# A change to a kernel

A Trainium2 kernel in raw Bass. Each change is traced through the code before it is run; then its result is given, and at the end why.

## The inputs

From the reference program:

~~~python
D_MODEL = 2048
BATCH = 1
SEQ = 256
DEPTH = 1
DEC_BATCH = 8
DEC_SEQ = 1
PAST_LEN = 2048
PAGE_SIZE = 128
CONV_WIDTH = D_MODEL // 2
RET_WIDTH = D_MODEL - CONV_WIDTH
RET_HEADS = 8
RET_HEAD_DIM = RET_WIDTH // RET_HEADS
CONV_K = 3
RET_CHUNK = 128
ROPE_BASE = 10000.0
IN_WIDTH = 3 * CONV_WIDTH + 4 * RET_WIDTH
PEER_HEADS = 8
PEER_NKEYS = 128
PEER_N = PEER_NKEYS * PEER_NKEYS
PEER_QDIM = 256
PEER_HALF = PEER_QDIM // 2
PEER_TOPK = 16
PEER_TOKEN_BLOCK = 128
EPS = 1e-6
GN_EPS = 1e-5
kernel_name = "hymba_conv_retention_peer_step"
_drawn_inputs = setup_inputs
def setup_inputs(seed: int = 0) -> dict:
    key = jax.random.key(seed)
    ks = jax.random.split(key, 16)
    f32 = jnp.float32
    nrm = lambda k, s, sc: jax.random.normal(k, s, f32) * sc
    return {
        'x_prompt': nrm(ks[0], (BATCH, SEQ, D_MODEL), 1.0),
        'x_sample': nrm(ks[1], (DEC_BATCH, DEC_SEQ, D_MODEL), 1.0),
        'state_conv': nrm(ks[2], (DEPTH, DEC_BATCH, CONV_K - 1, CONV_WIDTH), 1.0),
        'state_ret': nrm(ks[3], (DEPTH, DEC_BATCH, RET_HEADS, RET_HEAD_DIM, RET_HEAD_DIM), 1.0),
        'norm_mix_g': 1.0 + nrm(ks[4], (DEPTH, D_MODEL), 0.02),
        'w_in': nrm(ks[5], (DEPTH, D_MODEL, IN_WIDTH), D_MODEL ** -0.5),
        'conv_w': nrm(ks[6], (DEPTH, CONV_K, CONV_WIDTH), CONV_K ** -0.5),
        'ret_gn_g': 1.0 + nrm(ks[7], (DEPTH, RET_WIDTH), 0.02),
        'ret_gn_b': nrm(ks[8], (DEPTH, RET_WIDTH), 0.02),
        'w_out': nrm(ks[9], (DEPTH, D_MODEL, D_MODEL), D_MODEL ** -0.5),
        'norm_ffn_g': 1.0 + nrm(ks[10], (DEPTH, D_MODEL), 0.02),
        'peer_w_q': nrm(ks[11], (DEPTH, D_MODEL, PEER_HEADS * PEER_QDIM), D_MODEL ** -0.5),
        'peer_sub_keys': nrm(ks[12], (DEPTH, PEER_HEADS, 2, PEER_NKEYS, PEER_HALF), PEER_HALF ** -0.5),
        'peer_u': nrm(ks[13], (DEPTH, PEER_N, D_MODEL), D_MODEL ** -0.5),
        'peer_v': nrm(ks[14], (DEPTH, PEER_N, D_MODEL), PEER_HEADS ** -0.5),
        'norm_final_g': 1.0 + nrm(ks[15], (D_MODEL,), 0.02),
    }
def setup_inputs(seed=0):
    import zlib
    import numpy as np
    out = dict(_drawn_inputs(seed))
    spreads = {}
    factors = {'ret_gn_g': 11.877, 'ret_gn_b': 12.096, 'norm_final_g': 20.664, 'norm_ffn_g': 12.939}
    for name, (base, spread) in spreads.items():
        noise = np.random.default_rng([zlib.crc32(name.encode()), seed]).standard_normal(out[name].shape)
        drawn = base * np.exp(spread * noise) if base else spread * noise
        out[name] = __import__('jax').numpy.asarray(drawn.astype(out[name].dtype))
    for name, factor in factors.items():
        out[name] = (out[name] * factor).astype(out[name].dtype)
    return out
~~~

## The kernel

This version passes the check below. Parts that the changes do not touch are left out, as marked.

~~~python
from contextlib import ExitStack, contextmanager
import numpy as np
import concourse.bass as bass
from concourse import mybir
F32 = mybir.dt.float32
F32R = mybir.dt.float32r
U32 = mybir.dt.uint32
BF16 = mybir.dt.bfloat16
ALU = mybir.AluOpType
ACT = mybir.ActivationFunctionType
AX = mybir.AxisListType
P = 128
D = 2048
NPROMPT, NSAMPLE = 256, 8
T = NPROMPT + NSAMPLE
CH = D // P
HEADS = 8
# ... lines 18 to 20 left out
SETS = 2 * HEADS
# ... lines 22 to 26 left out
BANKS = 4
# ... lines 28 to 42 left out
T_HEADS, T_CONV, T_OUT, T_Q = 4 * HEADS, 3 * HEADS, CH, SETS
W_CONV = T_HEADS
W_OUT = W_CONV + T_CONV
W_Q = W_OUT + T_OUT
# ... lines 47 to 55 left out
assert W_CONV == BANKS * HEADS and W_CONV % (2 * BANKS) == 0
FREED_U0 = (T_HEADS + T_CONV) // BANKS
FREED_MAIN = FREED_U0 + LEAD * GROUP // BANKS
FREED_TAIL = FREED_MAIN + MIXED * OUTS_ROUND // BANKS
# ... lines 60 to 90 left out
def layout_consts():
    at = 0
    for name, n in (("ones", P), ("ident", P), ("iota", P), ("cosq", T), ("sinq", T), ("cosk", T), ("sink", T),
                    ("decay", HEADS * P), ("xi", HEADS * P), ("zeta", HEADS), ("gchunk", HEADS),
# ... lines 95 to 100 left out
def shape_constants():
# ... lines 102 to 125 left out
    put("zeta", np.exp((P - 1.0 - i[:, None]) * log_g[None, :]))
# ... lines 127 to 130 left out
class Chain:
    def __init__(self, eng, sem):
        self.eng, self.sem, self.base, self.k = eng, sem, 0, 0
    def did(self, ins):
        ins.then_inc(self.sem, 1)
        self.k += 1
# ... lines 137 to 139 left out
    def fori(self, lo, hi, per):
        base, k = self.base, self.k
        with self.eng.Fori(lo, hi) as i:
            self.base, self.k = base + k + (i - lo) * per, 0
            yield i
            assert self.k == per, f"{self.k} chained instructions in the loop's body, not {per}"
        self.base, self.k = base, k + (hi - lo) * per
def build(nc, halves, xT, conv_state, ret_state, norm_mix, conv_w, gn_g, gn_b, norm_ffn, keysT, norm_fin,
          consts, out_yT, out_conv, out_pret, out_sret):
    with ExitStack() as ctx:
        def sb(name, shape, dt=F32, scope=ctx):
            return scope.enter_context(nc.sbuf_tensor(name, shape, dt))
        def sem(name):
            return ctx.enter_context(nc.semaphore(name))
# ... lines 154 to 156 left out
        xhi = sb("xhi", [P, CH, T], F32R)
        xlo = sb("xlo", [P, CH, T], F32R)
# ... lines 159 to 181 left out
        v_tok = sb("v_tok", [P, 2, P], F32, mix)
        k_tok = sb("k_tok", [P, 2, P], F32, mix)
# ... lines 184 to 198 left out
        silu = sb("silu", [P, T], F32, mix)
# ... lines 200 to 207 left out
        yv = sb("yv", [P, T], F32, mix)
# ... lines 209 to 282 left out
        bank = [ctx.enter_context(nc.psum_tensor(f"bank{b}", [P, 512], F32)) for b in range(8)]
        ones, ident, iota = (keep[:, CONSTS[n][0]:sum(CONSTS[n])] for n in ("ones", "ident", "iota"))
        def table(name):
            a, n = CONSTS[name]
            return tables[:, a - KEEP:a - KEEP + n]
# ... lines 288 to 291 left out
        bank_free = [sem(f"bank_free{b}") for b in range(BANKS)]
# ... lines 293 to 309 left out
        root_ready = sem("root_ready")
        norm_ready = sem("norm_ready")
        swap_ready = sem("swap_ready")
        rot_ready = sem("rot_ready")
        values_saved = sem("values_saved")
        values_in = sem("values_in")
        outer_ready = sem("outer_ready")
        state2_ready = sem("state2_ready")
        turned = sem("turned")
        tok_ready = sem("tok_ready")
        att_ready = sem("att_ready")
        st_done = sem("st_done")
        s1_ready = sem("s1_ready")
        snew_ready = sem("snew_ready")
        s_part1 = sem("s_part1")
        s_rest1 = sem("s_rest1")
        s_part2 = sem("s_part2")
        s_parts_ready = sem("s_parts_ready")
        q_parts_ready = sem("q_parts_ready")
        os_ready = sem("os_ready")
        st_stored = sem("st_stored")
        s_in = sem("s_in")
        o_done = sem("o_done")
        o_ready = sem("o_ready")
        mean_done = sem("mean_done")
# ... lines 335 to 340 stand in the diff
        sc_done = sem("sc_done")
        sc_ready = sem("sc_ready")
        top_done = sem("top_done")
        packed_in = sem("packed_in")
        packed_done = sem("packed_done")
        unpacked_in = sem("unpacked_in")
        gate_shift = sem("gate_shift")
        gate_exp = sem("gate_exp")
        picks_ready = sem("picks_ready")
        picks_turned = sem("picks_turned")
        gb_ready = sem("gb_ready")
        gb_used = sem("gb_used")
        gb_out = sem("gb_out")
        gates_stored = [sem(f"gates_stored{i}") for i in range(2)]
        first_gates = [sem(f"first_gates{i}") for i in range(2)]
        gates_in = [sem(f"gates_in{i}") for i in range(2)]
        gt_ready = sem("gt_ready")
        wh_ready = sem("wh_ready")
        w_ready = sem("w_ready")
        y_scaled = sem("y_scaled")
        y_out = sem("y_out")
        stored = sem("stored")
        conv_stored = sem("conv_stored")
        dve_step = sem("dve_step")
        block = ctx.enter_context(nc.Block())
        def steps_of(h):
            if not isinstance(h, int):
                return True, True, True
            return h < HEADS, 1 <= h <= HEADS, h >= 2
        def y_turn(c):
# ... lines 371 to 376 stand in the diff
            return bass.ds((g % LEAD) * GROUP + k, 1)
        def stage_of(b):
            return b % 2 if b < BLOCKS else 0
        def stored_of(b, i):
            return sum(stage_of(n) == i for n in range(b))
        def wait_gates(eng, half):
            for i in range(2):
                eng.wait_ge(gates_stored[i], 16 * stored_of((half + 1) * BLOCKS, i))
        def expanded(buf):
            if buf is None:
                return wexp_hi, wexp_lo
            return xhi[:, buf * GROUP:(buf + 1) * GROUP], xlo[:, buf * GROUP:(buf + 1) * GROUP]
        def u_tile(g):
            return W_U0 if isinstance(g, int) and g == 0 else W_MAIN + (g - 1) * TILES_ROUND
        def v_tile(g):
            last = isinstance(g, int) and g == GROUPS - 1
            return W_MAIN + g * TILES_ROUND + (0 if last else GROUP)
        @block.sync
        def _(sp):
            def x_block(c):
                sp.dma_start(acc[:, 4 * c:4 * c + 4, :], xT[:, 4 * c:4 * c + 4, :]).then_inc(x_in[c], 16)
            def first_half(s):
                sp.dma_start(raw[:, s], halves[s]).then_inc(raw_full[s], 16)
            sp.dma_start(gains[:, 0, :], norm_mix).then_inc(gain_in, 16)
# ... lines 401 to 438 left out
        def _(pool):
# ... lines 440 to 450 left out
            def head(h, last):
# ... lines 452 to 456 left out
                pool.dma_start(vs_all[:].rearrange("p e b -> p (e b)"),
                               values.rearrange("e b -> (e b)").unsqueeze(0).to_broadcast([P, P * NSAMPLE]))\
# ... lines 459 to 467 left out
            pool.wait_ge(y_ready, 2 * HEADS)
# ... lines 469 to 495 left out
        def _(act):
            def hi_half(r, off):
                s = off % RING
                act.wait_ge(raw_full[s], 16 * (r + off // RING + 1))
                if not (isinstance(r, int) and RING * r + off < RING):
                    act.wait_ge(half_used, RING * r + off - (RING - 1))
                nc.scalar.copy(whi[:, s], raw[:, s]).then_inc(hi_done, 1)
            def ahead(r, k):
                hi_half(r, 2 * k + 2)
                hi_half(r, 2 * k + 3)
            def tile_done(r, k):
                act.wait_ge(half_used, RING * r + 2 * k + 2)
            def squares_of(c, n, src):
                if not (isinstance(n, int) and n < CH + 2):
                    act.wait_ge(sq_used, n - 1)
                nc.scalar.activation(pair[:, c % 2], src, ACT.Square).then_inc(sq_ready, 1)
            def root(n):
                act.wait_ge(ms_ready, n - 1)
                nc.scalar.activation(rstd, meansq, ACT.Abs_reciprocal_sqrt).then_inc(root_ready, 1)
            def root_of_sum(n):
                act.wait_ge(sum_done, n)
                nc.scalar.activation(rstd, bank[7][:, 0:T], ACT.Abs_reciprocal_sqrt, scale=1.0 / D)\
                    .then_inc(root_ready, 1)
            def load_root(n):
                nc.scalar.activation(warm[:, n + 1:n + 2], warm[:, 0:1], ACT.Abs_reciprocal_sqrt)
            def state_part(p, n):
                sem_, of, done = ((snew_ready, s_new, s_part1), (s_rest1, s_rest, s_part2))[n]
                for t in range(2):
# ... lines 524 to 529 stand in the diff
            def times_gains(i, c):
                nc.scalar.activation(xghi[:, c, :], acc[:, c, :], ACT.Identity, scale=gains[:, i, c:c + 1])\
                    .then_inc(xh_ready, 1)
            act.wait_ge(warm_set, 1)
            load_root(0)
            act.wait_ge(gain_in, 16)
            for c in range(CH):
                if c % 4 == 0:
                    act.wait_ge(x_in[c // 4], 16)
                times_gains(0, c)
                if c == 3:
                    hi_half(0, 0)
                if c == 11:
                    hi_half(0, 1)
            def first_squares():
                hi_half(0, 2)
                hi_half(0, 3)
                for c in range(CH):
                    if c >= SQ_RING + 2:
                        act.wait_ge(sq_used, c - SQ_RING + 1)
                    place = squares[:, c % SQ_RING] if c > 1 else pair[:, c]
                    nc.scalar.activation(place, acc[:, c, :], ACT.Square).then_inc(sq_ready, 1)
                    if c == HALF - 1:
                        hi_half(0, 4)
                for off in (5, 6):
                    hi_half(0, off)
                root_of_sum(1)
                hi_half(0, 7)
                ahead(0, 3)
            def head(h):
                r, first = h * 2, isinstance(h, int) and h == 0
                tiles, att, norm = steps_of(h)
                if first:
                    first_squares()
                elif loads_tiles(h):
# ... lines 565 to 572 stand in the diff
                    hi_half(r, 4)
                if att:
                    state_part(h - 1, 0)
                if loads_tiles(h) and not first:
                    hi_half(r, 5)
                if att:
                    act.wait_ge(st_done, h)
                    nc.scalar.copy(state1[:], bank[7][:, 0:P]).then_inc(s1_ready, 1)
                    state_part(h - 1, 1)
                if tiles:
                    tile_done(r, 1)
                    if not first:
                        act.wait_ge(rot_ready, h * 2)
                    swap(1)
                if loads_tiles(h) and not first:
                    ahead(r, 2)
                if att:
                    act.wait_ge(o_done, h)
                    nc.scalar.copy(oT[:, 0:NPROMPT], bank[6][:, 0:NPROMPT]).then_inc(o_ready, 1)
                if tiles:
                    tile_done(r, 2)
# ... lines 594 to 605 stand in the diff
            with act.Fori(2, HEADS) as h:
                head(h)
            head(HEADS)
# ... lines 609 to 616 stand in the diff
                ahead(r0, c)
                act.wait_ge(x1_ready, c + 1)
                squares_of(c, CH + c, acc[:, c, :])
                times_gains(1, c)
            samp_sets = samp.rearrange("p h c k -> p (h c) k")
            def scores_out(j, b):
                act.wait_ge(sc_done, j + 1)
                if not isinstance(j, int) or j >= 2:
                    act.wait_ge(top_done, j - 1)
                if isinstance(j, int) and j == 0:
                    act.wait_ge(r_tok_ready, 1)
                for t in range(2):
                    nc.scalar.activation(sc[:, b, t], bank[4 + b][:, t * NK:(t + 1) * NK], ACT.Identity,
                                         scale=r_tok[:, t:t + 1])
                nc.scalar.activation(samp_sets[0:NSAMPLE, bass.ds(j, 1)],
                                     bank[4 + b][0:NSAMPLE, 2 * NK:3 * NK].unsqueeze(1), ACT.Identity,
                                     scale=r_tok[0:NSAMPLE, 2:3]).then_inc(sc_ready, 1)
            r0 = W_Q // 2
            act.wait_ge(keys_in, 32)
            def query_tiles(i):
                for k in range(4):
                    ahead(r0 + i * 2, k)
                    first = isinstance(i, int) and i == 0
                    if first and k == 0:
                        root_of_sum(2)
                    tile_done(r0 + i * 2, k)
                    if not (first and k < 2):
                        act.wait_ge(sc_done, i * 4 + k - 1)
                    nc.scalar.copy(qs[:, k % 2], bank[k][:, 0:T]).then_inc(q_ready, 1)
# ... lines 646 to 648 left out
                    nc.scalar.copy(xhi[:, bass.ds(i * 4 + k, 1), :], pair[:, k % 2].unsqueeze(1)).then_inc(x2h_ready, 1)
# ... lines 650 to 653 left out
            def gelu_out(r, k, g):
                tile_done(r, k)
                b = k % BANKS
                nc.scalar.activation(hid[:, slot_of(g, k)], bank[b][:, 0:T].unsqueeze(1), ACT.Gelu)\
                    .then_inc(bank_free[b], 1)
            def stage_out(n):
# ... lines 660 to 664 left out
                nc.scalar.copy(stages[i][:, :, t0:t0 + GB], bank[4 + n % 2][:].rearrange("p (t a) -> p a t", t=GB))\
# ... lines 666 to 669 left out
            for n in range(LEAD_TILES):
                r, k = C_LEAD // 2, n
                ahead(r, k)
# ... lines 673 to 683 left out
            def weigh_hi(g, j, freed, buf):
                for k in (2 * j, 2 * j + 1):
# ... lines 686 to 688 left out
                    nc.scalar.copy(expanded(buf)[0][:, k:k + 1], hid[:, slot_of(g, k)]).then_inc(wh_ready, 1)
                if j % 2 and g + 1 < GROUPS:
                    fetch_gates(g + 1, j // 2)
            def rounds(g):
                r = C_MAIN // 2 + g * (TILES_ROUND // 2)
                for k in range(TILES_ROUND):
                    ahead(r, k)
# ... lines 696 to 704 left out
            def v_round(g, buf):
                r = C_TAIL // 2 + (g - MIXED) * (GROUP // 2)
                for k in range(GROUP):
                    ahead(r, k)
# ... lines 709 to 716 left out
            for c in range(CH):
                if c % 2 == 0 and c // 2 < GROUP - 1:
                    ahead(r, c // 2)
                act.wait_ge(bank_free[c % BANKS],
                            FREED_TAIL + (GROUPS - 1 - MIXED) * (CH // BANKS) + c // BANKS + 1)
                squares_of(c, 2 * CH + c, acc[:, c, :])
                nc.scalar.activation(acc[:, c, :], acc[:, c, :], ACT.Identity, scale=gains[:, 2, c:c + 1])\
# ... lines 724 to 726 left out
        def _(pe):
# ... lines 728 to 737 left out
            def out_free(o4, off):
                if o4 is None or isinstance(o4, int) and BANKS * o4 + off < BANKS:
                    return
                pe.wait_ge(bank_free[off % BANKS], o4 + off // BANKS)
            def tile(r, k, o4, off, hi_, lo_, waits=({}, {}), between=None):
                out_free(o4, off)
                b = bank[off % BANKS][:, 0:T]
# ... lines 745 to 774 left out
            def states(p):
                if not (isinstance(p, int) and p == 0):
                    pe.wait_ge(ms_ready, p)
                pe.wait_ge(tok_ready, p + 1)
                pe.wait_ge(att_ready, p + 1)
                for t in range(2):
                    mm = nc.tensor.matmul(bank[7][:, t * P:(t + 1) * P], k_tok[:, t], v_tok[:, t],
                                          start=True, stop=True)
                mm.then_inc(st_done, 1)
            def outputs(p):
                pe.wait_ge(s1_ready, p + 1)
                nc.tensor.matmul(bank[6][:, 0:P], v_tok[:, 0], scored[:, 0], start=True, stop=True)
                nc.tensor.matmul(bank[6][:, P:2 * P], v_tok[:, 1], scored[:, 1], start=True, stop=False)
# ... lines 788 to 803 left out
            def head(h):
                r, first = h * 2, isinstance(h, int) and h == 0
                tiles, att, _ = steps_of(h)
                for k, part in enumerate((turn, states, outputs, mean)):
# ... lines 808 to 812 left out
                    elif loads_tiles(h):
                        tile(W_CONV // 2, k, W_CONV // BANKS, k, xghi, xglo)
# ... lines 815 to 821 left out
            for k in range(BANKS, T_CONV):
                tile(W_CONV // 2, k, W_CONV // BANKS, k, xghi, xglo)
            def out_tiles(i):
                first = isinstance(i, int) and i == 0
                for k in range(4):
                    w = ({}, {})
                    if first and k == 0:
                        w = tuple({c: [(y_ready, y_turn(s * HALF + c) + 1)] for c in range(HALF)} for s in range(2))
                    if not first:
                        pe.wait_ge(x1_ready, i * 4 + k - 3)
                    tile(W_OUT // 2 + i * 2, k, FREED_U0 if first else None, k, xhi, xlo, w)
# ... lines 833 to 835 left out
            def score(j, b):
                pe.wait_ge(q_ready, j + 1)
                if not isinstance(j, int) or j >= 2:
# ... lines 839 to 843 left out
            def query_tiles(i):
                first = isinstance(i, int) and i == 0
                for k in range(4):
                    w = norm_waits(CH // 2) if first and k == 0 else ({}, {})
                    if first:
                        pe.wait_ge(x1_ready, CH - BANKS + k + 1)
# ... lines 850 to 872 left out
            def batch(n, e):
                pe.wait_ge(gb_ready, n + 1)
                if not (isinstance(n, int) and n < 2):
# ... lines 876 to 882 left out
            for k in range(GROUP):
                if k < BANKS:
                    pe.wait_ge(q_ready, SETS - BANKS + k + 1)
                    b = bank[k][:, 0:T]
                    for s in range(2):
                        w = {c: [(norm_ready, CH + s * HALF + c + 1)] for c in range(HALF)} if k == 0 else {}
                        half(C_LEAD // 2, 2 * k + s, b, [xhi[:, s * HALF + c, :] for c in range(HALF)],
                             [xlo[:, s * HALF + c, :] for c in range(HALF)], s == 0, s == 1, w)
                else:
                    tile(C_LEAD // 2, k, FREED_U0, k, xhi, xlo)
            def lead_tile(g, k):
                tile(C_LEAD // 2 + g * (GROUP // 2), k, FREED_U0 + g * (GROUP // BANKS), k, xhi, xlo)
# ... lines 895 to 909 left out
            def v_tiles(r, k0, o4, off0, g, buf, hook):
                w_hi, w_lo = expanded(buf)
                for k in range(GROUP):
                    for s in range(2):
# ... lines 914 to 916 left out
                        half(r, 2 * (k0 + k) + s, bank[off % BANKS][:, 0:T], [w_hi[:, c] for c in range(GROUP)],
                             [w_lo[:, c] for c in range(GROUP)], True, True, w)
                    hook(k0 + k)
            def rounds(g):
                r = C_MAIN // 2 + g * (TILES_ROUND // 2)
                o4 = FREED_MAIN + g * (OUTS_ROUND // BANKS)
# ... lines 923 to 925 left out
                for k in range(GROUP):
                    tile(r, k, o4, k, xhi, xlo)
                    hook(k)
                v_tiles(r, GROUP, o4, GROUP, g, None, hook)
            def v_round(g, buf):
                v_tiles(C_TAIL // 2 + (g - MIXED) * (GROUP // 2), 0, FREED_TAIL + (g - MIXED) * (CH // BANKS), 0, g, buf,
# ... lines 932 to 938 left out
        def _(dve):
# ... lines 940 to 942 left out
            def lo_half(r, off):
                s = off % RING
                dve.wait_ge(hi_done, RING * r + off + 1)
                v.tensor_tensor(wlo[:, s], raw[:, s], whi[:, s].bitcast(F32), ALU.subtract).then_inc(lo_done, 1)
            def ahead(r, k):
                lo_half(r, 2 * k + 2)
                lo_half(r, 2 * k + 3)
            def tile_done(r, k):
                dve.wait_ge(half_used, RING * r + 2 * k + 2)
            def mean_square(scale, eps, src, need):
                for s_, n_ in need:
                    dve.wait_ge(s_, n_)
                v.tensor_scalar(meansq, src, scale, eps, ALU.mult, ALU.add).then_inc(ms_ready, 1)
            def reciprocal_root(n, out=rstd, mean=meansq, scale=1.0):
                dve.wait_ge(root_ready, n)
                ch.did(v.scalar_tensor_tensor(out=newton, in0=rstd, scalar=-0.5 * scale, in1=mean, op0=ALU.mult, op1=ALU.mult))
                ch.wait()
                ch.did(v.tensor_tensor(newton, newton, rstd, ALU.mult))
                ch.wait()
                ch.did(v.scalar_tensor_tensor(out=out, in0=newton, scalar=1.5, in1=rstd, op0=ALU.add, op1=ALU.mult))
                ch.wait()
            def times_gains_low(i, c):
                dve.wait_ge(xh_ready, i * CH + c + 1)
                ins = v.scalar_tensor_tensor(out=xglo[:, c, :], in0=acc[:, c, :], scalar=gains[:, i, c:c + 1],
                                             in1=xghi[:, c, :].bitcast(F32), op0=ALU.mult, op1=ALU.subtract)
# ... lines 968 to 982 left out
            def first_norm():
                for c in range(2, CH, 2):
                    dve.wait_ge(sq_ready, c + 2)
                    if c > 2:
                        dve.wait_ge(sq_used, c)
                    two = squares[:, c % SQ_RING:c % SQ_RING + 2]
                    if c == 2:
                        v.scalar_tensor_tensor(out=pair[:], in0=pair[:], scalar=EPS * D / P / 2, in1=two,
                                               op0=ALU.add, op1=ALU.add).then_inc(sq_used, 4)
                    else:
                        v.tensor_tensor(pair[:], pair[:], two, ALU.add).then_inc(sq_used, 2)
                    if c == HALF - 2:
                        lo_half(0, 4)
                lo_half(0, 5)
                lo_half(0, 6)
                reciprocal_root(1, rx[:], bank[7][:, 0:T], 1.0 / D)
                lo_half(0, 7)
                dve.wait_ge(consts_in, 16 * CONST_LOADS)
                at = CONSTS["cosq"][0] - KEEP
                four = tables[:, at:at + 4 * T].rearrange("p (n t) -> p n t", n=4)
                ch.did(v.tensor_tensor(four, four, rx[:].unsqueeze(1).to_broadcast([P, 4, T]), ALU.mult))
                ch.wait()
            def rotate(dst, b, cos, sin, n):
                dve.wait_ge(swap_ready, n + 1)
                if not (isinstance(n, int) and n == 0):
                    dve.wait_ge(rot_ready, n)
                v.tensor_tensor(dst[:], bank[b][:, 0:T], table(cos), ALU.mult).then_inc(bank_free[b], 1)
# ... lines 1010 to 1021 stand in the diff
            def outer_products(p):
                dve.wait_ge(values_in, p * 16 + 16)
                v.tensor_tensor(outer[:], vs_all[:].rearrange("p e b -> p b e"),
                                kT[:, NPROMPT:T].unsqueeze(2).to_broadcast([P, NSAMPLE, P]), ALU.mult)\
                    .then_inc(outer_ready, 1)
            def new_states(p):
                dve.wait_ge(s_in, (p + 1) * 16)
                dve.wait_ge(outer_ready, p + 1)
                if not (isinstance(p, int) and p == 0):
                    dve.wait_ge(st_stored, p * 32)
                for t in range(2):
                    v.scalar_tensor_tensor(
                        out=s_new[:, 4 * t:4 * t + 4, :], in0=s_old[:, 4 * t:4 * t + 4, :],
                        scalar=of_head("gone", p), in1=outer[:, 4 * t:4 * t + 4, :],
                        op0=ALU.mult, op1=ALU.add).then_inc(snew_ready, 1)
            def state_rests(p):
                for t in range(2):
                    some = slice(4 * t, 4 * t + 4)
                    dve.wait_ge(s_part1, 2 * p + t + 1)
                    v.tensor_tensor(s_rest[:, some], s_new[:, some], s_parts[:, 0, some], ALU.subtract)\
                        .then_inc(s_rest1, 1)
            def second_state(p):
                dve.wait_ge(st_done, p + 1)
                dve.wait_ge(s1_ready, p + 1)
                v.scalar_tensor_tensor(out=state2[:], in0=state1[:], scalar=of_head("gchunk", p),
                                       in1=bank[7][:, P:2 * P], op0=ALU.mult, op1=ALU.add).then_inc(state2_ready, 1)
            def state_lasts(p):
                for t in range(2):
                    some = slice(4 * t, 4 * t + 4)
                    dve.wait_ge(s_part2, 2 * p + t + 1)
                    v.tensor_tensor(s_parts[:, 2, some], s_rest[:, some], s_parts[:, 1, some], ALU.subtract)\
                        .then_inc(s_parts_ready, 1)
            def query_parts(p):
                dve.wait_ge(rot_ready, p * 2 + 2)
                ch.did(v.tensor_copy(q_parts[:, :, 0], qT[:, NPROMPT:T]))
                ch.wait()
                ch.did(v.tensor_tensor(q_rest[:], qT[:, NPROMPT:T], q_parts[:, :, 0], ALU.subtract))
                ch.wait()
                ch.did(v.tensor_copy(q_parts[:, :, 1], q_rest[:]))
                ch.wait()
                v.tensor_tensor(q_parts[:, :, 2], q_rest[:], q_parts[:, :, 1], ALU.subtract).then_inc(q_parts_ready, 1)
            def sample_outputs(p):
                dve.wait_ge(o_ready, p + 1)
                v.tensor_reduce(oT[:, NPROMPT:T], bank[6][:, NPROMPT:NPROMPT + PARTS * NSAMPLE]
                                .rearrange("p (s n) -> p s n", n=PARTS), AX.X, ALU.add).then_inc(os_ready, 1)
            def deviation(p):
                dve.wait_ge(o_ready, p + 1)
                dve.wait_ge(mean_done, p + 1)
                v.scalar_tensor_tensor(out=dev[:], in0=bank[7][:, 0:T], scalar=-1.0 / HD, in1=oT[:],
                                       op0=ALU.mult, op1=ALU.add).then_inc(dev_ready, 1)
            def normed(p):
                reciprocal_root(p + 2)
                if not (isinstance(p, int) and p == 0):
                    dve.wait_ge(y_ready, y_turn(p) if isinstance(p, int) else p)
                ch.did(v.tensor_tensor(yv[:], dev[:], rstd, ALU.mult))
                ch.wait()
                ch.did(v.tensor_scalar(yv[:], yv[:], gn[:, 0, bass.ds(p, 1)], gn[:, 1, bass.ds(p, 1)],
# ... lines 1079 to 1086 stand in the diff
                    dve.wait_ge(values_saved, h * 16)
                v.tensor_tensor(vT[:], bank[0][:, 0:T], rx[:], ALU.mult).then_inc(bank_free[0], 1)
            def gates_out(p):
                dve.wait_ge(half_used, RING * (p * 2) + 2 * BANKS)
                v.tensor_tensor(gate_raw[:], bank[3][:, 0:T], rx[:], ALU.mult).then_inc(bank_free[3], 1)
            def head(h):
                r, first = h * 2, isinstance(h, int) and h == 0
                tiles, att, norm = steps_of(h)
                if loads_tiles(h):
                    ahead(r, 0)
                if first:
                    first_norm()
                    values_out(h)
                if norm:
                    mean_square(1.0 / HD, GN_EPS, bank[7][:, 0:T], [(var_done, h - 1)])
                if att:
                    attention_in(h - 1)
                    outer_products(h - 1)
                    new_states(h - 1)
                if tiles and not first:
                    values_out(h)
                if loads_tiles(h) and not first:
                    lo_half(r, 4)
                if att:
                    state_rests(h - 1)
                if loads_tiles(h) and not first:
                    lo_half(r, 5)
                if att:
                    second_state(h - 1)
                    state_lasts(h - 1)
                if loads_tiles(h) and not first:
                    ahead(r, 2)
                if att:
                    dve.wait_ge(o_done, h)
                    sample_outputs(h - 1)
                    gates_out(h - 1)
                if norm:
                    normed(h - 2)
                if att:
                    deviation(h - 1)
                if tiles:
                    tile_done(r, 1)
                    rotate(kT, 1, "cosk", "sink", h * 2)
                    tile_done(r, 2)
# ... lines 1131 to 1136 stand in the diff
                    ch.did(v.tensor_tensor(rx2[:], rx[:], rx[:], ALU.mult))
            def split_y(c):
                ch.wait()
                ch.did(v.tensor_copy(xhi[:, bass.ds(c, 1), :], yv[:].unsqueeze(1)))
                ch.wait()
                v.tensor_tensor(xlo[:, bass.ds(c, 1), :], yv[:].unsqueeze(1),
# ... lines 1143 to 1149 stand in the diff
                nonlocal split_to
                while split_to < min(k, T_CONV - 1):
                    split_to += 1
                    ahead(W_CONV // 2, split_to)
            def channel(c):
                r, o4, j = W_CONV // 2, W_CONV // BANKS, c
                sel = bass.ds(c, 1)
                dve.wait_ge(y_ready, y_turn(HEADS + c))
                ch.did(v.tensor_copy(us[:, 0:2, :], sconv[:, sel].rearrange("p c a b -> p (c a) b")))
                conv_ahead(3 * j + 1)
                bh, bc, bb = ((3 * j + n) % BANKS for n in range(3))
                tile_done(r, 3 * j)
                v.tensor_tensor(hcs[:], bank[bh][:, 0:T], rx2[:], ALU.mult).then_inc(bank_free[bh], 1)
                tile_done(r, 3 * j + 1)
                dve.wait_ge(bank_free[bh], o4 + (3 * j) // BANKS + 1)
                ch.did(v.tensor_tensor(us[:, 2, :], bank[bc][:, NPROMPT:T], hcs[:, NPROMPT:T], ALU.mult))
                v.tensor_tensor(up[:, 2:], bank[bc][:, 0:NPROMPT], hcs[:, 0:NPROMPT], ALU.mult)\
                    .then_inc(bank_free[bc], 1)
                dve.wait_ge(bank_free[bc], o4 + (3 * j + 1) // BANKS + 1)
                if c:
                    conv_ahead(max(3 * j + 2, BANKS + 2))
                ch.wait()
                taps = [cw[:, sel, n:n + 1].rearrange("p c n -> p (c n)") for n in range(3)]
                v.tensor_copy(conv_out[:, sel, 0:2].rearrange("p c n -> p (c n)"), up[:, NPROMPT:])
                ch.did(v.tensor_copy(conv_out[:, sel, 2:].rearrange("p c n -> p (c n)"),
                                     us[:, 1:3, :].rearrange("p a b -> p (a b)")))
                v.tensor_scalar(yv[:, 0:NPROMPT], up[:, 0:NPROMPT], taps[0], None, ALU.mult)
                ch.did(v.tensor_scalar(yv[:, NPROMPT:], us[:, 0, :], taps[0], None, ALU.mult))
                for n in range(1, 3):
                    ch.wait()
                    v.scalar_tensor_tensor(out=yv[:, 0:NPROMPT], in0=up[:, n:n + NPROMPT], scalar=taps[n],
                                           in1=yv[:, 0:NPROMPT], op0=ALU.mult, op1=ALU.add)
                    ch.did(v.scalar_tensor_tensor(out=yv[:, NPROMPT:], in0=us[:, n, :], scalar=taps[n],
                                                  in1=yv[:, NPROMPT:], op0=ALU.mult, op1=ALU.add))
                tile_done(r, 3 * j + 2)
                ch.wait()
                v.tensor_tensor(yv[:], yv[:], bank[bb][:, 0:T], ALU.mult).then_inc(bank_free[bb], 1)
                dve.wait_ge(bank_free[bb], o4 + (3 * j + 2) // BANKS + 1)
                ch.did(v.tensor_tensor(yv[:], yv[:], rx[:], ALU.mult))
                split_y(HEADS + c)
                if c:
                    conv_ahead(3 * j + 3)
            head(HEADS)
            ch.did(v.memset(up[:, 0:2], 0.0))
            channel(0)
# ... lines 1195 to 1200 stand in the diff
                ahead(W_OUT // 2, c)
                tile_done(W_OUT // 2, c)
                v.tensor_tensor(acc[:, c, :], bank[c % BANKS][:, 0:T], acc[:, c, :], ALU.add).then_inc(x1_ready, 1)
                if c:
                    add_square(c - 1, CH + c - 1, pair[:, (c - 1) % 2])
                    times_gains_low(1, c - 1)
            add_square(CH - 1, 2 * CH - 1, pair[:, 1])
            times_gains_low(1, CH - 1)
            def x2_product(n, e):
                if not (isinstance(n, int) and n < 2):
                    dve.wait_ge(norm_ready, CH + n - 1)
                c = bass.ds(n, 1)
                v.scalar_tensor_tensor(out=pair[:, e:e + 1], in0=acc[:, c, :],
                                       scalar=gains[:, 1, c], in1=rstd.unsqueeze(1),
                                       op0=ALU.mult, op1=ALU.mult).then_inc(x2_ready, 1)
            def x2_low(n, e):
                dve.wait_ge(x2h_ready, n + 1)
                c = bass.ds(n, 1)
                v.tensor_tensor(xlo[:, c, :], pair[:, e:e + 1], xhi[:, c, :].bitcast(F32), ALU.subtract)\
                    .then_inc(norm_ready, 1)
            def hold():
                ch.wait()
                v.memset(idle, 0.0)
            paced = [2 * C_LEAD + 2]
# ... lines 1225 to 1250 left out
            def top_set(j, b, k, step=no_step):
                dve.wait_ge(sc_ready, j + 1)
                if not (isinstance(j, int) and j == 0):
# ... lines 1254 to 1258 left out
            def keep_sets(i):
                dve.wait_ge(top_done, i * 4 + 4)
                heads = bass.ds(i * 2, 2)
# ... lines 1262 to 1267 left out
            def query_tiles(i):
                for k in range(4):
                    ahead(W_Q // 2 + i * 2, k)
                    if isinstance(i, int) and k == 0:
# ... lines 1272 to 1276 left out
                    if isinstance(i, int) and k == 1:
# ... lines 1278 to 1284 left out
            with ch.fori(1, SETS // 4, 4 * 3 + 1) as i:
# ... lines 1286 to 1292 left out
            def sums(out, lists, middle):
                first, second = lists
                at = 0
                for a0, na, nb in RECTS:
# ... lines 1297 to 1301 left out
                    last = v.tensor_tensor(o, first[place + (slice(a0, a0 + na),)].unsqueeze(k + 1).to_broadcast(shape),
                                           second[place + (slice(0, nb),)].unsqueeze(k).to_broadcast(shape), ALU.add)
                    at += na * nb
                return last
            def compare(n, m, with_, op):
                shape = [n, m * TOPK, TOPK // 2, 2]
                return v.tensor_tensor(marks[0:n, 0:m * TOPK * TOPK].rearrange("p (q a d) -> p q a d", a=TOPK // 2, d=2),
                                       twin[0:n, 0:m * TOPK].unsqueeze(2).to_broadcast(shape),
                                       with_[0:n].rearrange("p (a d) -> p a d", d=2).unsqueeze(1).to_broadcast(shape),
                                       op)
            def marked_sum(out, n, m, values, step):
                def view(x):
                    return x[0:n, 0:m * TOPK * TOPK].rearrange("p (m k a) -> p m k a", k=TOPK, a=TOPK)
                ch.did(v.tensor_tensor(view(marked), view(marks), values.to_broadcast([n, m, TOPK, TOPK]), ALU.mult))
# ... lines 1316 to 1319 left out
            def decode(n, m, places, ids1, ids2, out1, out2, step=no_step):
                def lists(x):
                    return x[0:n, 0:m * TOPK].rearrange("p (m a) -> p m a", a=TOPK)
                def pairs(x):
                    return x.rearrange("p m k -> p (m k)").unsqueeze(2).to_broadcast([n, m * TOPK, 2])
                v.tensor_copy(lists(keys1)[:, :, 0:1], ids1[:, :, 0:1])
                v.tensor_tensor(lists(keys1)[:, :, 1:], ids1[:, :, 1:], ids1[:, :, :TOPK - 1], ALU.subtract)
# ... lines 1327 to 1331 left out
                marked_sum(out1, n, m, lists(keys1).unsqueeze(2), step)
                marked_sum(row_of[0:n, 0:m], n, m, rows16[0:n, 1].unsqueeze(1).unsqueeze(1), step)
                step()
                ch.did(v.tensor_tensor(twin[0:n, 0:m * TOPK], pairs(places), pairs(row_of[0:n, 0:m]), ALU.subtract))
# ... lines 1336 to 1338 left out
                marked_sum(out2, n, m, lists(keys2).unsqueeze(2), step)
# ... lines 1340 to 1345 left out
            def route(h):
                sel = slice(h, h + 1)
                ch.wait()
                ch.did(v.tensor_copy(cand1.unsqueeze(2), cand[:, :, sel]))
# ... lines 1350 to 1353 left out
                v.tensor_copy(pickv[:, 0:2, sel], pval.unsqueeze(2))
                ch.did(v.tensor_copy(places[:, :, sel], ppos.unsqueeze(2)))
# ... lines 1356 to 1383 left out
            for n, t in ROWS:
                nt = t.stop - t.start
                last = v.tensor_tensor(pshift[0:n, t], pickv[0:n, t],
                                       pickv[0:n, t, :, 0:1].to_broadcast([n, nt, HEADS, TOPK]), ALU.subtract)
# ... lines 1388 to 1407 left out
            for n, t in ROWS:
                nt = t.stop - t.start
                last = v.tensor_tensor(pgate[0:n, t], pexp[0:n, t],
                                       precip[0:n, t].unsqueeze(3).to_broadcast([n, nt, HEADS, TOPK]), ALU.mult)
# ... lines 1412 to 1415 left out
            def twice(x):
                return x.unsqueeze(2).to_broadcast([P, T, 2])
# ... lines 1418 to 1421 left out
            ch.did(v.tensor_tensor(gate_rest[:, 0], bank[6][:, 0:T], gate_parts[:, 0, :, 0], ALU.subtract))
# ... lines 1423 to 1425 left out
            ch.did(v.tensor_tensor(gate_parts[:, 2], twice(gate_rest[:, 0]), gate_parts[:, 1], ALU.subtract))
            ch.wait()
            def batch_in(n):
# ... lines 1429 to 1433 left out
                def equal(out, ids, picks, k):
                    shape = [P, GB, k // 2, 2]
                    return v.tensor_tensor(out.rearrange("p t (a d) -> p t a d", d=2),
                                           ids.rearrange("p (a d) -> p a d", d=2).unsqueeze(1).to_broadcast(shape),
                                           picks[:, tokens_of(b)].unsqueeze(2).to_broadcast(shape), ALU.is_equal)
# ... lines 1439 to 1442 left out
                for part in range(PARTS):
                    last = v.tensor_tensor(gated1[:, e, part].rearrange("p t (a d) -> p t a d", d=2),
                                           onehot1[:].rearrange("p t (a d) -> p t a d", d=2),
                                           gate_parts[:, part, tokens_of(b)].unsqueeze(2).to_broadcast(shape),
                                           ALU.mult)
                last.then_inc(gb_ready, 1)
            def hidden(freed):
                for b in range(BANKS):
# ... lines 1451 to 1453 left out
            for n in range(BATCH_AT - 1, LEAD_TILES):
                ahead(C_LEAD // 2, n)
                for m in LEAD_BATCHES.get(n + 1, ()):
                    batch_in(m)
            def weigh(g, j, buf):
                if j < QUAD:
                    for k in (2 * j, 2 * j + 1):
# ... lines 1461 to 1466 left out
                        v.tensor_tensor(one, one, here[:, k // QUAD, :, k % QUAD], ALU.mult).then_inc(gt_ready, 1)
                if 0 < j <= QUAD:
                    hi, lo = expanded(buf)
                    for k in (2 * j - 2, 2 * j - 1):
                        dve.wait_ge(wh_ready, g * GROUP + k + 1)
                        v.tensor_tensor(lo[:, k:k + 1], hid[:, slot_of(g, k)], hi[:, k:k + 1].bitcast(F32),
                                        ALU.subtract).then_inc(w_ready, 1)
            def add_out(r, k, off, j):
                dve.wait_ge(half_used, RING * r + 2 * k + j % 2 + 1)
                v.tensor_tensor(acc[:, j, :], bank[off % BANKS][:, 0:T], acc[:, j, :], ALU.add)\
                    .then_inc(bank_free[off % BANKS], 1)
# ... lines 1478 to 1483 left out
            def rounds(g):
                r = C_MAIN // 2 + g * (TILES_ROUND // 2)
                if g == 0 or g >= LEAD:
                    hidden(FREED_MAIN + g * (OUTS_ROUND // BANKS))
                for k in range(TILES_ROUND):
                    ahead(r, k)
# ... lines 1490 to 1499 left out
            def v_round(g, buf):
# ... lines 1501 to 1503 left out
                for k in range(GROUP):
                    ahead(r, k)
# ... lines 1506 to 1514 left out
            for k in range(GROUP):
                if k < GROUP - 1:
                    ahead(r, k)
# ... lines 1518 to 1523 left out
            for c, n in FINAL:
                part = acc[:, c:c + n, :]
                v.tensor_tensor(part, part, rstd.unsqueeze(1).to_broadcast([P, n, T]), ALU.mult).then_inc(y_out, 1)
# ... lines 1527 to 1585 left out
~~~

## The check

Each version is built for the chip and then run in the instruction-level simulator with its race detector on. The run must end, and the outputs must be finite and agree with the reference within bounds. A version can fail by a data race, a semaphore race, a deadlock, NaN or inf, wrong values, a read of memory that it has not written, or a refusal by the build. The simulator fills memory that was never written with NaN and refuses most reads of bytes that still belong to an earlier tile. The race detector takes semaphore waits and drains, with what follows from them, as order. Queue order serves between TensorE's matmuls and transposes, except in the row-tile case below; on another engine it does not order a compute instruction's write after an earlier compute instruction's read, whatever the distance. It also counts as data races, when nothing orders them, two engines on one PSUM bank and 32-partition quadrant, reads included; two matmuls from different row tiles of one tiling mode into one bank and quadrant; and two Pool instructions in which different Q7 cores both read or both write the same 16 partitions, the cores being counted from each operand's start partition. A wait on an engine's compute instruction covers its earlier compute instructions. Most reads of SBUF or PSUM bytes last written under another tensor's name are refused, padding included.

## Change 1, to the kernel above

~~~diff
--- before.py
+++ after.py
@@ -335,6 +335,8 @@
         dev_ready = sem("dev_ready")
         dsq_ready = sem("dsq_ready")
         var_done = sem("var_done")
+        y_made = sem("y_made")
+        y_high = sem("y_high")
         y_ready = sem("y_ready")
         x1_ready = sem("x1_ready")
         q_ready = sem("q_ready")
@@ -371,6 +373,8 @@
             return {HEADS - 1: HEADS, HEADS: HEADS - 1}.get(c, c)
         def loads_tiles(h):
             return not isinstance(h, int) or h <= HEADS
+        def of_head(name, p, n=1):
+            return table(name)[:, bass.ds(p * n, n)]
         def tokens_of(b):
             return bass.ds(b * GB, GB)
         def slot_of(g, k):
@@ -524,6 +528,9 @@
                     act.wait_ge(sem_, 2 * p + t + 1)
                     some = slice(4 * t, 4 * t + 4)
                     nc.scalar.copy(s_parts[:, n, some], of[:, some]).then_inc(done, 1)
+            def high_y(p):
+                act.wait_ge(y_made, p + 1)
+                nc.scalar.copy(xhi[:, bass.ds(p, 1), :], yv[:].unsqueeze(1)).then_inc(y_high, 1)
             def swap(k):
                 nc.scalar.copy(swapped[0:64, k - 1], bank[k][64:128, 0:T])
                 nc.scalar.copy(swapped[64:128, k - 1], bank[k][0:64, 0:T]).then_inc(swap_ready, 1)
@@ -565,8 +572,9 @@
                     ahead(r, 0)
                 if att:
                     act.wait_ge(turned, h)
-                    nc.scalar.copy(v_tok[:], bank[4][:, 0:2 * P].rearrange("p (c e) -> p c e", c=2))\
-                        .then_inc(tok_ready, 1)
+                    nc.scalar.copy(v_tok[:], bank[4][:, 0:2 * P].rearrange("p (c e) -> p c e", c=2))
+                    nc.scalar.activation(k_tok[:], bank[5][:, 0:2 * P].rearrange("p (c e) -> p c e", c=2),
+                                         ACT.Identity, scale=of_head("zeta", h - 1)).then_inc(tok_ready, 1)
                 if norm:
                     root(h)
                 if loads_tiles(h) and not first:
@@ -594,12 +602,14 @@
                     swap(2)
                 if loads_tiles(h) and not first:
                     ahead(r, 3)
+                if norm and (not isinstance(h, int) or h <= HEADS):
+                    high_y(h - 2)
                 if att:
                     act.wait_ge(dev_ready, h)
                     nc.scalar.activation(gnorm[:], dev[:], ACT.Square).then_inc(dsq_ready, 1)
                     act.wait_ge(bank_free[3], h)
                     if not (isinstance(h, int) and h < 2):
-                        act.wait_ge(y_ready, h - 1)
+                        act.wait_ge(y_made, h - 1)
                     nc.scalar.activation(silu[:], gate_raw[:], ACT.Silu).then_inc(silu_done, 1)
             for h in range(2):
                 head(h)
@@ -609,8 +619,10 @@
             r0 = W_CONV // 2
             ahead(r0, BANKS)
             head(HEADS + 1)
+            ahead(r0, BANKS + 1)
+            high_y(HEADS - 1)
             load_root(1)
-            for k in range(BANKS + 1, T_CONV):
+            for k in range(BANKS + 2, T_CONV):
                 ahead(r0, k)
             r0 = W_OUT // 2
             for c in range(CH):
@@ -1010,12 +1022,8 @@
                 ch.did(v.tensor_tensor(rot[:], swapped[:, b - 1], table(sin), ALU.mult))
                 ch.wait()
                 v.tensor_tensor(dst[:], dst[:], rot[:], ALU.add).then_inc(rot_ready, 1)
-            def of_head(name, p, n=1):
-                return table(name)[:, bass.ds(p * n, n)]
             def attention_in(p):
                 dve.wait_ge(turned, p + 1)
-                v.tensor_scalar(k_tok[:], bank[5][:, 0:2 * P].rearrange("p (c e) -> p c e", c=2),
-                                of_head("zeta", p), None, ALU.mult)
                 v.tensor_tensor(scored[:], bank[6][:, 0:2 * P].rearrange("p (c e) -> p c e", c=2),
                                 of_head("decay", p, P).unsqueeze(1).to_broadcast([P, 2, P]), ALU.mult)
                 v.tensor_tensor(qx[:], qT[:, P:2 * P], of_head("xi", p, P), ALU.mult).then_inc(att_ready, 1)
@@ -1079,8 +1087,12 @@
                                        ALU.mult, ALU.add))
                 ch.wait()
                 dve.wait_ge(silu_done, p + 1)
-                ch.did(v.tensor_tensor(yv[:], yv[:], silu[:], ALU.mult))
-                split_y(p)
+                v.tensor_tensor(yv[:], yv[:], silu[:], ALU.mult).then_inc(y_made, 1)
+            def low_y(p):
+                dve.wait_ge(y_high, p + 1)
+                c = bass.ds(p, 1)
+                v.tensor_tensor(xlo[:, c, :], yv[:].unsqueeze(1), xhi[:, c, :].bitcast(F32), ALU.subtract)\
+                    .then_inc(y_ready, 1)
             def values_out(h):
                 tile_done(h * 2, 0)
                 if not (isinstance(h, int) and h == 0):
@@ -1131,6 +1143,8 @@
                     rotate(qT, 2, "cosq", "sinq", h * 2 + 1)
                 if loads_tiles(h):
                     ahead(r, 3)
+                if norm:
+                    low_y(h - 2)
                 if tiles:
                     query_parts(h)
                 if tiles and first:
@@ -1143,7 +1157,7 @@
                                 xhi[:, bass.ds(c, 1), :].bitcast(F32), ALU.subtract).then_inc(y_ready, 1)
             for h in range(2):
                 head(h)
-            with ch.fori(2, HEADS, 12) as h:
+            with ch.fori(2, HEADS, 10) as h:
                 head(h)
             split_to = BANKS - 1
             def conv_ahead(k):
@@ -1195,6 +1209,7 @@
             mean_square(1.0 / HD, GN_EPS, bank[7][:, 0:T], [(var_done, HEADS)])
             conv_ahead(BANKS + 1)
             normed(HEADS - 1)
+            low_y(HEADS - 1)
             for c in range(1, HEADS):
                 channel(c)
             for c in range(CH):
~~~

### Trace

1. The hunks in order.
- Semaphores `y_made` and `y_high` are added.
- `of_head` moves up to the scope of `build`.
- ACT gains `high_y(p)`: yv to `xhi[:, p]`, waiting on y_made and incrementing y_high.
- ACT writes `k_tok` from bank 5 with scale zeta. `tok_ready` now follows that second instruction.
- ACT heads call `high_y(h - 2)` for h up to HEADS. The wait before silu changes from y_ready to y_made.
- ACT tail: `ahead(r0, BANKS + 1)` and `high_y(HEADS - 1)` come before `load_root(1)`, and the loop starts at BANKS + 2.
- DVE loses `of_head` and the k_tok product.
- `normed` ends with an increment of y_made, and `low_y(p)` writes xlo and increments y_ready.
- `low_y(h - 2)` goes after `ahead(r, 3)`. The chain count goes from 12 to 10, and `low_y(HEADS - 1)` follows the last `normed`.

2. k_tok operands. Are they legal on ACT? Bank 5 is PSUM input, k_tok is an SBUF fp32 output [P,2,P], and the scale is a [P,1] pointer. The Trainium skill's ScalarE page gives ACTIVATE `func(scale * in + bias)` with a per-partition pointer scale, and PSUM reads are allowed. Identity with scale already serves `times_gains`. The column is register-held, `bass.ds(h - 1, 1)` in the zeta table of HEADS columns; h = 1..8 gives 0..7, in range.

3. Who orders ACT after the DMA of zeta? ACT has no printed consts_in wait. `act.wait_ge(turned, h)` follows PE's turn of kT, and kT comes from `rotate` on DVE, after `dve.wait_ge(consts_in, 16 * CONST_LOADS)` in `first_norm`. PE's wait inside `turn` is left out, but turning kT needs that write. DVE's in-place scaling covers the four cos and sin tables only, other bytes than zeta.

4. k_tok and bank 5 reuse. Could ACT overwrite k_tok while `states(p-1)` reads it? The wait on turned p+1 is met by PE's `turn(p)`, queued after `states(p-1)`, so it covers those matmuls, exactly as v_tok needs. Could PE rewrite bank 5 under ACT's read? `states(p)` waits `tok_ready, p + 1`, and the increment sits on the k_tok activation, after both reads. `turn(p+1)` comes behind. DVE now reads bank 6 while ACT reads 4 and 5: separate banks. att_ready no longer stands for k_tok, but states waits for both.

5. Chain count. In one DVE body of h in 2..7: `query_parts` 3, two `rotate` 2, `reciprocal_root` 3, `normed` 2 (dev times rstd, then gain and bias). The sum is 10. The removed ones were the silu product and the copy in `split_y`, so 12 - 2 agrees and the assert holds.

6. yv from write to reads. The silu product follows `ch.wait()` and `silu_done, p + 1`, then increments y_made to p+1. ACT's `high_y(p)` waits for that. `low_y(p)` waits y_high p+1, so both its yv and its xhi reads are ordered after the writers. It needs no chain wait of its own.

7. yv reuse. `normed(p)` waits y_ready at p (head 8: y_turn(6) = 6), which is low_y(p-1), which itself followed ACT's copy; both readers are covered. Channel 0 waits y_turn(8) = 7, that is heads 0..6 finished, the last by `low_y(6)` in head(8). Channel 0 makes y_ready 8; `normed(7)` waits y_turn(7) = 8; low_y(7) makes 9; channel 1 waits 9. The total is 8 + 8 = 16, which Pool's `2 * HEADS` awaits.

8. xhi for PE. `out_tiles` waits `y_turn(c) + 1`: c = 7 needs 9, c = 8 needs 8, c = 0 needs 1. Each increment by DVE in `low_y` follows y_high, so ACT's write is ordered as well. If earlier DVE reads shared those bytes, y_made covers them, being a later instruction of DVE.

9. silu reuse. At head h ACT overwrites silu, last read by `normed(h-2)`, whose increment makes y_made h-1. `act.wait_ge(y_made, h - 1)` is exact: h = 2 waits 1, h = 8 waits 7. The first two heads skip it: head 0 writes no silu and head 1 writes the first.

10. gate_raw, which y_ready might have protected. `gates_out(p)` overwrites it in DVE head p+1, after `sample_outputs` waited `o_ready, p + 1`. ACT issues that copy in head p+1, behind silu of head p, so the read is covered without y_ready.

11. Is there a cycle in a middle trip, h = 4? ACT runs root(4), the oT copy, swap(2), ahead(r,3), then waits y_made 3. DVE reaches `normed(2)` after `ahead(r, 2)`, `sample_outputs` and `gates_out(3)`; all of ACT's parts for these (hi halves, o_ready, root_ready) stand earlier in ACT's queue. `normed(2)` wants y_ready 2, from low_y(1) in head 3, and silu_done 3, from ACT head 3. So y_made comes.

12. The other direction. DVE then goes through `deviation(3)`, both rotates and `ahead(r, 3)` to `low_y(2)`. Both swaps and hi halves 8 and 9 precede `high_y` on ACT, and high_y precedes the dev_ready wait. `mean_done` needs `o_ready` and `os_ready`, given before high_y and normed, and PE's tile 3 has its bank 3 freed by `gates_out(3)` before normed. Nothing points back.

13. First and last trips. h = 2 has y_made 1 from normed(0), which waits on no y_ready. Head 8 on ACT is an int not above HEADS, so high_y(6) runs, and DVE's head(8) calls normed(6) first. Head 9 skips `high_y` by the `h <= HEADS` test.

14. The tail. DVE runs channel(0), mean_square, `conv_ahead(5)`, normed(7). With split_to at 3, conv_ahead(5) splits halves of ahead 4 and 5 and needs their hi_done. ACT gives ahead(4), root(9), ahead(5), and only then `high_y(7)`. Had ahead(5) stayed below high_y, the two engines would block; the moved line closes that.

15. Can ACT's ahead(5) itself stall? With a ring of 4 it needs conv tile 4 used. Tile 4's lo halves 8 and 9 came in DVE head 8, and bank 0 is freed by channel 0 (count 9 = o4 + 1). DVE has passed both by then. Channel 1 needs ahead(6), which ACT issues from the loop starting at BANKS + 2 after high_y(7). No half is skipped or doubled.

16. Values: hi is the F32R copy, now by ACT as in `hi_half`, and lo is yv minus that hi, so their sum is kept. k_tok is the same fp32 product. y_made is raised only by DVE and y_high only by ACT, in order, so no other increment can meet a wait.

17. Weighing: no fault was found. The riskiest new access is ACT's read of yv beside DVE's next write to it; `dve.wait_ge(y_ready, y_turn(p) if isinstance(p, int) else p)` closes it through y_high. What is left is the unprinted body of `turn` and the register-held scale on ACT. The forecast is that the version passes.

Verdict before the run: it passes the check (chance of passing: 91 in 100).

### Result

The version passed the check. It also gave the right result on a Trainium2 chip.

## Why change 1 passed

A near version deadlocked:

~~~text
DeadlockException: Deadlock detected!
simulate(): machine quiescent with 47 timeline(s) still parked — deadlock:
  core 0 I-1316: parked on SemWait { wait: SyncWait { sync_type: semaphore, id: 159, ant_name: Some("y_made"), wait_mode: sem_ge_imm, wait_value: Some(8), wait_reg: None }, receive_overhead_ns: 8 }
  core 0 I-22365: parked on SemWait { wait: SyncWait { sync_type: semaphore, id: 104, ant_name: Some("hi_done"), wait_mode: sem_ge_imm, wait_value: Some(77), wait_reg: None }, receive_overhead_ns: 7 }
[cut]
~~~

From that version to this one:

~~~diff
--- before.py
+++ after.py
@@ -610,5 +610,5 @@
                     act.wait_ge(bank_free[3], h)
                     if not (isinstance(h, int) and h < 2):
-                        act.wait_ge(y_ready, h - 1)
+                        act.wait_ge(y_made, h - 1)
                     nc.scalar.activation(silu[:], gate_raw[:], ACT.Silu).then_inc(silu_done, 1)
             for h in range(2):
@@ -620,7 +620,8 @@
             ahead(r0, BANKS)
             head(HEADS + 1)
+            ahead(r0, BANKS + 1)
             high_y(HEADS - 1)
             load_root(1)
-            for k in range(BANKS + 1, T_CONV):
+            for k in range(BANKS + 2, T_CONV):
                 ahead(r0, k)
             r0 = W_OUT // 2
~~~

The change could most easily have broken in the tail after the last head. On DVE, `conv_ahead(BANKS + 1)` stands before `normed(HEADS - 1)`, the only source of the eighth `y_made`. It runs `ahead` 4 and 5, which split halves 10 to 13 (conv tiles 5 and 6), and needs their hi halves from ACT. ACT now copies y in `high_y(HEADS - 1)`, which waits for `y_made` 8. The line `ahead(r0, BANKS + 1)` ahead of it keeps both engines moving.

The near version issued `high_y(HEADS - 1)` first. Its message shows `y_made` at 8 and `hi_done` at 77. The second is `RING * r + off + 1` with RING 4, r 16 and off 12, the first half of `ahead` 5. The parked lines are therefore likely ACT's `high_y` and DVE's `lo_half`, each ahead of the instruction that the other needs. The rule comes from the code, an in-order queue per engine, and the message confirms it.

In this version ACT's `ahead(5)` waits at most for `half_used` 74, the end of conv tile 4. That tile needs halves 8 and 9 and bank 0 at 9, which DVE gave in `head(HEADS)` and `channel(0)`. The loop from `BANKS + 2` repeats nothing. The silu wait on `y_made` is not needed against this deadlock.

The trace in hindsight. The forecast was right. Step 14 decided it: it set DVE's `conv_ahead(5)` before `normed(7)` against ACT's `ahead(5)` before `high_y(7)`, and said that with the reverse "the two engines would block". The near version's run shows that block. Step 13 is wrong in one detail: `normed(0)` runs inside the loop with `p` in a register, so it does issue the `y_ready` wait, for 0, which is met at once. Recounted: ten chained instructions in step 5; `y_turn` 6, 8 and 7 for heads 6 and 7 and channel 0, with a total of 16, in step 7; bank 0 at 9 in step 15.

Steps 3 and 4 rest on the unprinted `turn`, and step 12 partly on the unprinted order in PE's head. Step 17 named yv's reuse as the riskiest, though the tail order is what a run broke. The pass, in the simulator and on the chip, settles the doubts about `turn` and the register-held scale for this version.

To carry over. When a step moves to another engine and adds a round trip between two in-order queues, list for each engine what it issues before its new wait, and check that everything the other engine needs before its matching increment is already issued, above all in the unrolled tail, where the order differs from the loop's.
